# A change to a kernel

A Trainium2 kernel in raw Bass. Each change is traced through the code before it is run; then its result is given, and at the end why.

## The inputs

From the reference program:

~~~python
D_MODEL = 1024
BATCH = 1
SEQ = 256
DEPTH = 1
GRID_W = 64
CTX_LEN = 256
CHUNK = 128
RET_HEADS = 4
RET_DK = 128
RET_DV = 128
ML_HEADS = 4
ML_DH = 128
RET_W = RET_HEADS * RET_DK
RET_VW = RET_HEADS * RET_DV
ML_W = ML_HEADS * ML_DH
N_ML_GATES = 4 * ML_HEADS
FFN_HIDDEN = -((-8 * D_MODEL) // (3 * 256)) * 256
ROPE_BASE = 10000.0
EPS = 1e-6
IN_WIDTHS = (RET_W, RET_W, RET_VW, RET_VW, ML_W, ML_W, ML_W, ML_W, N_ML_GATES, D_MODEL, D_MODEL)
IN_COLS = sum(IN_WIDTHS)
DEPTH_2 = 2
NORM_EPS = 1e-6
NEG_INF = -1e30
A_HEADS = 8
A_KV_HEADS = 2
A_HEAD_DIM = 64
WINDOW = 128
A_BLOCK = 128
B_WIDTH = 512
B_GROUPS = 4
B_CHUNK = 128
C_HEADS = 8
C_Q_LORA = 384
C_KV_LORA = 256
C_NOPE = 64
C_ROPE = 32
C_V = 64
C_BLOCK = 128
D_WIDTH = 512
D_CONV = 3
N_EXPERTS = 16
EXPERT_FF = 1024
EC_FACTOR = 2
A_Q_W = A_HEADS * A_HEAD_DIM
A_KV_W = A_KV_HEADS * A_HEAD_DIM
EVEN_CTX_COLS = 2 * A_KV_W
EVEN_IN = EVEN_CTX_COLS + A_Q_W + 2 * B_WIDTH
EVEN_OUT = A_Q_W + B_WIDTH
def setup_inputs(seed=0):
    out = dict(first_inputs(seed))
    for name, value in second_inputs(seed + 1).items():
        if name != "x":
            out[name + "_2"] = value
    return out
def setup_inputs(seed=0):
    import zlib
    import numpy as np
    out = dict(_drawn_inputs(seed))
    spreads = {}
    factors = {'norm1_gain': 4.389,
     'norm2_gain': 7.098,
     'mod_b_2': 3.621,
     'norm2_g_2': 3.657,
     'ev_sink_2': 8.0,
     'ev_sgu_norm_g_2': 5.561,
     'ev_sgu_b_2': 2.891,
     'od_q_norm_g_2': 8.0,
     'od_w_uq_2': 2.916,
     'od_kv_norm_g_2': 8.0}
    for name, (base, spread) in spreads.items():
        noise = np.random.default_rng([zlib.crc32(name.encode()), seed]).standard_normal(out[name].shape)
        drawn = base * np.exp(spread * noise) if base else spread * noise
        out[name] = jnp.asarray(drawn.astype(out[name].dtype))
    for name, factor in factors.items():
        out[name] = (out[name] * factor).astype(out[name].dtype)
    return out
~~~

## The kernel

This version passes the check below. Parts that the changes do not touch are left out, as marked.

~~~python
from contextlib import ExitStack
import concourse.bass as bass
import numpy as np
from concourse import mybir
F32 = mybir.dt.float32
ACT = mybir.ActivationFunctionType
ALU = mybir.AluOpType
AX = mybir.AxisListType.X
P = 128
D = 1024
KD = D // P
N = 256
TC = N // P
HEADS = 4
# ... lines 15 to 17 left out
EARLY, SLOTS = 6, 7
# ... lines 19 to 24 left out
HD_SCALE = float(P) ** -0.5
C_ID, C_LE, C_GE, C_ONE, C_SWAP, C_SEL, C_IOTA, C_PICK, C_RT, C_END = 0, 128, 256, 384, 512, 640, 644, 676, 680, 714
R_TS, R_ST, R_T1, R_TR, R_COS, R_SIN, R_SF, R_SB, R_END = 0, 256, 512, 768, 1024, 1280, 1536, 1538, 1540
M_COS, M_SIN, M_SWAP, M_HI, M_LO, M_END = 0, 256, 512, 640, 768, 896
# ... lines 29 to 195 left out
    def new(self, job, late=False):
        assert job not in self.place, job
        if late:
            b, self.next_late = self.next_late, 4 + (self.next_late - 3) % 4
        else:
            b, self.next_bank = self.next_bank, (self.next_bank + 1) % 8
        self.turns[b] += 1
        self.place[job] = (b, self.turns[b])
        return self.turns[b]
    def at(self, job):
        return self.place[job]
    def bank(self, job):
        return self.banks[:, self.at(job)[0], :]
    def is_free(self, job):
        b, turn = self.at(job)
        return self.drained[b], turn - 1
    def fills(self, job):
        return self.filled[self.at(job)[0]], 1
    def is_filled(self, job):
        b, turn = self.at(job)
        return self.filled[b], turn
    def is_drained(self, job):
        b, turn = self.at(job)
        return self.drained[b], turn
class Lane:
    def __init__(self, jobs, own, flag):
        self.jobs, self.own, self.flag = jobs, own, flag
        self.n, self.raised, self.last = 0, {}, None
    def steps(self):
        self.n += 1
        self.last = (self.own, self.n)
        return self.own, 1
    def raises(self, name):
        self.raised[name] = self.raised.get(name, 0) + 1
        self.last = (self.flag(name), self.raised[name])
        return self.flag(name), 1
    def frees(self, job):
        self.last = self.jobs.is_drained(job)
        return self.last[0], 1
def two_blocks(nc, t, widths, out):
    with ExitStack() as ctx:
        def sb(name, cols):
            return ctx.enter_context(nc.sbuf_tensor(name, [P, cols], F32))
        semaphores = {}
        def flag(name):
            if name not in semaphores:
                semaphores[name] = ctx.enter_context(nc.semaphore(name))
            return semaphores[name]
        ring = ctx.enter_context(nc.sbuf_tensor("ring", [P, SLOTS, 4096], F32))
# ... lines 245 to 249 left out
        phase = sb("phase", R_END)
        vec = sb("vec", V_END)
        mod = ctx.enter_context(nc.sbuf_tensor("mod", [P, 3, 48, 2], F32))
        sil_c = ctx.enter_context(nc.sbuf_tensor("sil_c", [P, KD, 32], F32))
# ... lines 254 to 259 stand in the diff
        def carve(at, *shape):
            n = int(np.prod(shape))
            assert at + n <= 16384, (at, shape)
            v = arena[:, at:at + n]
            if len(shape) == 1:
                return v
            names = "abcd"[:len(shape)]
            return v.rearrange(f"p ({' '.join(names)}) -> p {' '.join(names)}",
                               **dict(zip(names[1:], shape[1:])))
# ... lines 269 to 271 left out
        swap128 = const[:, C_SWAP:C_SWAP + P]
# ... lines 273 to 295 left out
        rqT, mqT = carve(0, HEADS, N), carve(1024, HEADS, N)
        rg, mo = carve(2048, TC, 512), carve(3072, TC, 512)
        decay = carve(4096, HEADS, 512)
        rkT, mkT = carve(6160, HEADS, N), carve(7184, HEADS, N)
# ... lines 300 to 308 left out
        p_ret = ring[:, EARLY, 0:1024].rearrange("p (a n) -> p a n", a=2)
        q_ret = ring[:, EARLY, 1024:2048].rearrange("p (a d n) -> p a d n", a=2, d=2)
# ... lines 311 to 316 left out
        merged = carve(6160, KD, N)
        f_g = carve(6160, KF, N)
        f_sil = carve(12320, 2, N)
# ... lines 320 to 325 stand in the diff
        e_gain = carve(15360, 512)
        e_ws = carve(15872, 4, P)
        o_k, o_q, o_v = carve(0, AH, 512), carve(4096, AH, N), carve(6144, 4, 512)
# ... lines 329 to 334 left out
        tokens_of = carve(8192, 4, D)
# ... lines 336 to 341 left out
        def y_of(s, g):
            if g == 0:
                return hT[:].rearrange("p a b c -> p (a b c)")[:, 2048 * s + 1024:2048 * s + 2048]
            return carve(8192 + 2048 * ((g - 1) % 2) + 1024 * s, D)
# ... lines 346 to 368 left out
        rws = [phase[:, 1024 + P * l:1024 + P * l + P].rearrange("p (k e) -> p k e", e=E) for l in range(DEPTH2)]
# ... lines 370 to 375 left out
        place, before, landed = {}, {}, {}
# ... lines 377 to 398 left out
        jobs = Jobs(banks, filled, drained)
# ... lines 400 to 412 left out
        def flat(a):
            names = "abcd"[:len(a.shape) - 1]
            return a.rearrange(f"p {' '.join(names)} -> p ({' '.join(names)})") if len(names) > 1 else a
        def columns(a, n):
            return a.unsqueeze(2).broadcast_to((a.shape[0], a.shape[1], n))
        def over(a, n):
            return a.unsqueeze(1).broadcast_to((a.shape[0], n, a.shape[1]))
# ... lines 420 to 426 left out
        def _(eng):
            mm = nc.tensor.matmul
# ... lines 429 to 521 left out
            for n in ("rk", "rv", "mk", "mv"):
# ... lines 523 to 530 left out
                for c in range(TC):
                    job = f"x_{n}{c}"
# ... lines 533 to 542 left out
                if n == "rk":
# ... lines 544 to 550 left out
                    turn("gate_cols", [(64 * (2 * y + c), r[0:64, P * c:P * c + P])
                                       for y, r in enumerate((row_g, row_e)) for c in range(TC)]).then_inc(*jobs.fills("gate_cols"))
# ... lines 553 to 555 left out
                    mm(o[:, 0:64], mc[0:64, :].broadcast_to((64, P)), ident[0:64, 0:64], start=True, stop=True).then_inc(*jobs.fills("mc_rep"))
# ... lines 557 to 568 left out
            for d in range(2):
                for a in range(2):
                    job = f"s_ml{d}{a}"
                    if jobs.new(job) > 1:
                        eng.wait_ge(*jobs.is_free(job))
                    o = jobs.bank(job)
                    project([(o[:, 129 * j:129 * j + 129],
# ... lines 576 to 591 stand in the diff
                    job = f"x_{n}{c}"
                    if jobs.new(job) > 1:
                        eng.wait_ge(*jobs.is_free(job))
                    o = jobs.bank(job)
                    if n in ("rg", "mo"):
# ... lines 597 to 602 left out
            eng.wait_ge(flag("rope_ret"), 4)
            def ret_scores(h):
# ... lines 605 to 608 left out
                project([(o[:, N * s:N * s + N], [(rkT[:, h, P * s:P * s + P], rqT[:, h, :])])
# ... lines 610 to 781 left out
            def attention(tag, tiles, p, pT, scores, values):
                T = len(tiles)
                for i in range(T + PV_BEHIND):
                    if i < T:
# ... lines 786 to 790 left out
                        for y in range(2):
                            job = f"{tag}_s{i}{y}"
                            a, b = scores(s, c, j, y)
                            mm(jobs.bank(job)[:, 0:b.shape[-1]], a, b, start=True, stop=True).then_inc(*jobs.fills(job))
# ... lines 795 to 804 left out
                    if i >= PV_BEHIND:
# ... lines 806 to 814 left out
                        for q in range(kc):
                            for y in range(2):
                                mm(o[64 * y:64 * y + 64, P * c:P * c + P], values(s, q, j, y), pT[n % 2][:, y, q, :],
                                   start=(q == 0), stop=(q == kc - 1), skip_group_check=True)
                        eng.wait_ge(flag(f"reciprocal_{tag}"), n + 1)
                        for y in range(2):
                            ins = mm(o[64 * y:64 * y + 64, N + P * c:N + P * c + P],
# ... lines 822 to 836 left out
            for j in range(2):
                if jobs.new(f"e_q{j}") > 1:
                    eng.wait_ge(*jobs.is_free(f"e_q{j}"))
                even_q(j, 1)
            k_ins, v_ins = even_kv(0)
            k_ins.then_inc(*jobs.fills("e_k"))
            v_ins.then_inc(*jobs.fills("e_v"))
            used("ekv", "e_v")
            for j in range(4):
                job = f"e_q{j}"
                if j >= 2:
                    if jobs.new(job) > 1:
                        eng.wait_ge(*jobs.is_free(job))
                    even_q(j, 1)
# ... lines 851 to 870 stand in the diff
                    job = f"{n}{c}"
                    if jobs.new(job) > 1:
                        eng.wait_ge(*jobs.is_free(job))
# ... lines 874 to 879 left out
            eng.wait_ge(flag("rope_even"), 3)
            eng.wait_ge(*jobs.is_drained("e_v"))
            def routing_bias(l, streams):
# ... lines 883 to 887 left out
                mm(jobs.bank(job)[:, 0:m], ones, bias_part[:, 0:m], start=True, stop=True).then_inc(*jobs.fills(job))
            def routing_round(l, streams, a):
                for s in streams:
# ... lines 891 to 896 left out
                    for j in range(2):
                        mm(o[32 * j:32 * j + 32, 0:N], router_w[:, 2 * a + j, :], (xT, cT)[s][:, 2 * a + j, :],
                           start=(a == 0), stop=(a == 3), skip_group_check=True)
                    for j in range(2):
                        ins = mm(o[64 + 32 * j:96 + 32 * j, 0:N], ones[:, 0:32], hT[:, s, 2 * a + j, :],
# ... lines 902 to 904 left out
            def tokens_turned(l, s, c, a):
# ... lines 906 to 909 left out
                for j in range(4):
                    ins = mm(o[:, P * j:P * j + P], (xT, cT)[s][:, 4 * a + j, P * c:P * c + P], ident,
# ... lines 912 to 1202 left out
        def _(eng):
            def load(name):
# ... lines 1205 to 1209 left out
                if s == SLOTS + 1:
                    eng.dma_start(flat(cT[:]), src[:, 0:2048]).then_inc(arrived[s], 16)
                    eng.dma_start(flat(hT[:, 1]), src[:, 2048:4096]).then_inc(arrived[s], 16)
                elif s == SLOTS:
                    eng.dma_start(carve(4096, 4096), src).then_inc(arrived[s], 16)
                else:
                    eng.dma_start(ring[:, s, 0:cols], src).then_inc(arrived[s], 16)
            def release(name):
                gone = before[name]
                if gone is None:
                    if place[name] == EARLY:
                        eng.wait_ge(flag("mods_summed"), len(mod_order))
                elif gone in mod_order:
                    eng.wait_ge(flag("mods_summed"), mod_order.index(gone) + 1)
# ... lines 1224 to 1231 left out
            eng.dma_start(flat(cT[:]), t["ctx"]).then_inc(flag("ctx_in"), 16)
            eng.dma_start(flat(xT[:]), t["x"]).then_inc(flag("x_in"), 16)
# ... lines 1234 to 1236 left out
            eng.dma_start(phase[:], t["const_ret"]).then_inc(flag("ret_consts_in"), 16)
            eng.dma_start(flat(mg_w), t["gates"]).then_inc(flag("gate_weights_in"), 16)
            for name in names[4:]:
                if name in beside:
                    continue
                if before[name] == "m_up":
                    eng.wait_ge(*jobs.is_filled(last_job["m_up"]))
                    eng.dma_start(flat(cT[:]), t["ctx_2"]).then_inc(flag("ctx2_in"), 16)
                    eng.dma_start(phase[:, 0:M_END], t["const_even"]).then_inc(flag("even_consts_in"), 16)
                    eng.dma_start(e_gain, t["sgu_gain"].broadcast_to((P, 512))).then_inc(flag("gain_in"), 16)
                    eng.dma_start(flat(e_ws), t["sgu_w"]).then_inc(flag("ws_in"), 16)
                    eng.dma_start(phase[:, 1024:1024 + P * DEPTH2], t["router"]).then_inc(flag("router_in"), 16)
                if name == "x0_0":
                    eng.wait_ge(*jobs.is_filled("eu3"))
                    eng.dma_start(flat(e_bias), t["sgu_bias"].broadcast_to((P, 512))).then_inc(flag("bias_in"), 16)
                if name == "ock":
                    eng.wait_ge(flag("att_out_even"), 1)
                    eng.dma_start(phase[:, 0:M_END], t["const_odd"]).then_inc(flag("odd_consts_in"), 16)
# ... lines 1255 to 1265 left out
            for a in range(2):
                eng.wait_ge(flag("out_normed"), 4 * a + 4)
                eng.dma_start(out[:, 1024 * a:1024 * a + 1024],
                              flat(xT[:, 4 * a:4 * a + 4, :])).then_inc(flag("out_written"), 16)
# ... lines 1270 to 1274 left out
        def _(eng):
            act = Lane(jobs, flag("act_done"), flag)
            A = nc.scalar.activation
            def mod_copy(l, b):
                eng.wait_ge(*jobs.is_filled(f"mod_{l}{b}"))
                o = jobs.bank(f"mod_{l}{b}")
                A(modrow, o[:, :], ACT.Copy).then_inc(*act.frees(f"mod_{l}{b}"))
# ... lines 1282 to 1289 left out
            def stds(tag, s, width=N, n=D):
# ... lines 1291 to 1293 left out
                A(o[:, 0:width], o[:, 0:width], ACT.Sqrt, scale=1.0 / n, bias=eps).then_inc(*act.raises("std"))
            def affine(s, L, c, which, hname):
                for k in range(KD // 2):
                    ins = A(hT[:, s, k, :], hT[:, s, k, :], ACT.Identity, scale=gainA[:, s, k:k + 1],
                            bias=shift_of(L, which, c, k))
                ins.then_inc(*act.raises(hname))
            def scale_shift(tag, s, L, c, which, hname):
                for a in range(4):
                    eng.wait_ge(flag(f"{tag}_divided{s}"), a + 1)
                    A(hT[:, s, 2 * a, :], hT[:, s, 2 * a, :], ACT.Identity, scale=gainA[:, s, 2 * a:2 * a + 1],
# ... lines 1304 to 1306 left out
            for i, v in enumerate((V_C, V_CC, V_C2, V_CC2)):
# ... lines 1308 to 1320 left out
            def log_sigmoid_part(dst, x, flagged):
# ... lines 1322 to 1324 left out
                A(dst, dst, ACT.Exp, scale=-1.0).then_inc(*act.steps())
# ... lines 1326 to 1331 left out
            for i, s in enumerate((1, 0)):
                eng.wait_ge(flag("forget_rows"), i + 1)
                log_sigmoid_part(rL[0:64, :], rF[0:64, :], "log1p")
                eng.wait_ge(flag("stabilised"), i + 1)
                eng.wait_ge(*act.last)
                if s == 1:
# ... lines 1338 to 1343 stand in the diff
                        eng.wait_ge(*jobs.is_filled(f"c_rv{c}"))
                        o = jobs.bank(f"c_rv{c}")
                        A(vc_r[:, c, :], o[:, :], ACT.Copy).then_inc(*act.frees(f"c_rv{c}"))
                    if n == "mv":
                        eng.wait_ge(*jobs.is_filled(f"c_mv{c}"))
                        o = jobs.bank(f"c_mv{c}")
                        A(vc_m[:, c, :, 0:P], o[:, :].rearrange("p (h d) -> p h d", h=HEADS), ACT.Copy).then_inc(*act.frees(f"c_mv{c}"))
                for c in range(TC):
# ... lines 1352 to 1357 stand in the diff
                        A(rv[:, c, :], o[:, :], ACT.Copy).then_inc(*act.frees(job))
                    else:
                        A(mv[:, c, :, 0:P], o[:, :].rearrange("p (h d) -> p h d", h=HEADS), ACT.Copy).then_inc(*act.frees(job))
            eng.wait_ge(*jobs.is_filled("s_ml11"))
            eng.wait_ge(*act.last)
            for h in range(HEADS):
                A(decay[:, h, 0:N], phase[:, R_TS:R_TS + N], ACT.Exp, scale=lg[:, h:h + 1]).then_inc(*act.steps())
                ins = A(decay[:, h, N:2 * N], phase[:, R_ST:R_ST + N], ACT.Exp, scale=lg[:, 4 + h:5 + h])
                if h < HEADS - 1:
                    ins.then_inc(*act.steps())
            ins.then_inc(*act.raises("decays"))
            for n, dst in (("rq", rqT), ("mq", mqT)):
# ... lines 1370 to 1375 stand in the diff
                o = jobs.bank(f"x_rg{c}")
                A(rg[:, c, :], o[:, :], ACT.Silu).then_inc(*act.frees(f"x_rg{c}"))
            for c in range(TC):
                eng.wait_ge(*jobs.is_filled(f"x_mo{c}"))
                o = jobs.bank(f"x_mo{c}")
                A(mo[:, c, :], o[:, :], ACT.Sigmoid).then_inc(*act.frees(f"x_mo{c}"))
            def ret_decays(h):
                if h >= 2:
                    eng.wait_ge(*jobs.is_filled(f"ro{h - 2}"))
                for d in range(2):
                    eng.wait_ge(*act.last)
                    A(q_ret[:, h % 2, d, :], phase[:, (R_T1, R_TR)[d]:(R_T1, R_TR)[d] + N], ACT.Exp,
                               scale=lg[:, 4 * d + h:4 * d + h + 1]).then_inc(*act.raises("ret_decay"))
            def gate_copy(h):
                job = f"bg{h // 2}{h % 2}"
                eng.wait_ge(*jobs.is_filled(job))
                A(flat(sig_r[:, 2 * h:2 * h + 2, :]), jobs.bank(job)[:, :], ACT.Copy).then_inc(*act.frees(job))
            def ml_exps(h):
                if h >= 2:
                    eng.wait_ge(*jobs.is_filled(f"mo{h - 2}1"))
                for d in range(2):
# ... lines 1397 to 1400 left out
                    A(q_ml[:, h % 2, d, :], o[:, 0:N], ACT.Exp, scale=-1.0,
                                bias=mc_rep[:, 32 * d + h:32 * d + h + 1]).then_inc(*act.frees(job))
                    A(p_ml[:, h % 2, d, :], p_ml[:, h % 2, d, :], ACT.Exp, scale=-1.0).then_inc(*act.raises("ml_weighted"))
# ... lines 1404 to 1419 left out
            for m, y in enumerate((ret, ml)):
# ... lines 1421 to 1430 left out
                A(segs[:, 8 * m:8 * m + 8], segs[:, 8 * m:8 * m + 8], ACT.Sqrt, scale=1.0 / P, bias=eps).then_inc(*act.raises("head_std"))
            eng.wait_ge(*act.last)
            A(flat(sig_r), flat(sig_r), ACT.Sigmoid).then_inc(*act.raises("sig_r"))
            for b in (2, 3):
                for a in range(2):
# ... lines 1436 to 1438 left out
                    A(flat(sig_m[:, n:n + 2, :]), o[:, :], ACT.Sigmoid).then_inc(*act.frees(f"bg{b}{a}"))
            for m in range(2):
                for a in range(2):
                    eng.wait_ge(*jobs.is_filled(f"yT{m}{a}"))
                    o = jobs.bank(f"yT{m}{a}")
                    A(flat(yT[:, 4 * m + 2 * a:4 * m + 2 * a + 2, :]), o[:, :], ACT.Copy).then_inc(*act.frees(f"yT{m}{a}"))
# ... lines 1445 to 1461 left out
            def attention(tag, tiles, p, pT, scale, with_sink):
                T = len(tiles)
                for i in range(T + 2):
                    if i >= 2:
# ... lines 1466 to 1472 left out
                        for y in range(2):
                            job = f"{tag}_t{n}{y}"
                            eng.wait_ge(*jobs.is_filled(job))
                            A(pT[n % 2][:, y, 0:kc, :], jobs.bank(job)[:, 0:P * kc].rearrange("p (k n) -> p k n", n=P),
                              ACT.Copy).then_inc(*act.frees(job))
                    if i < T:
# ... lines 1479 to 1484 left out
                        for y in range(2):
                            job = f"{tag}_s{i}{y}"
                            eng.wait_ge(*jobs.is_filled(job))
                            A(p[:, i % 2, y, 0:w], jobs.bank(job)[:, 0:w], ACT.Exp, bias=a[:, 2 + y:3 + y], scale=scale,
                              accum_out=a[:, 4 + y:5 + y]).then_inc(*act.frees(job))
                    if tag == "oa" and i in CONV_AT:
# ... lines 1491 to 1493 left out
                        A(flat(o_hh[:, 2 * a:2 * a + 2, :]), o[:, :], ACT.Copy).then_inc(*act.frees(f"{n}{a}"))
# ... lines 1495 to 1497 left out
            eng.wait_ge(*jobs.is_filled("e_k"))
            o = jobs.bank("e_k")
            A(e_k, o[:, :], ACT.Copy).then_inc(*act.frees("e_k"))
            for j in range(4):
# ... lines 1502 to 1507 stand in the diff
                A(e_w[:, c, :], o[:, :], ACT.Gelu_apprx_tanh, accum_out=lnst[:, c, 0:1]).then_inc(*act.frees(f"ew{c}"))
            for c in range(4):
                eng.wait_ge(*jobs.is_filled(f"eu{c}"))
                o = jobs.bank(f"eu{c}")
                A(e_u[:, c, :], o[:, :], ACT.Gelu_apprx_tanh).then_inc(*act.frees(f"eu{c}"))
                if c == 0:
                    eng.wait_ge(flag("sgu_var"), 1)
                    eng.wait_ge(*act.last)
                    A(lnst[:, :, 2], lnst[:, :, 2], ACT.Sqrt, scale=1.0 / 512, bias=eps).then_inc(*act.raises("sgu_std"))
            attention("ea", EVEN_TILES, e_p, e_pT, 64.0 ** -0.5, True)
            def routed(l, streams, residuals):
# ... lines 1519 to 1527 left out
                A(rms4[:, 0:2 * ns], sums, ACT.Sqrt, scale=1.0 / D, bias=eps).then_inc(*act.raises("std"))
# ... lines 1529 to 1532 left out
                for s in streams:
                    for c in range(TC):
                        for a in range(2):
                            job = f"th{l}{s}{c}{a}"
                            eng.wait_ge(*jobs.is_filled(job))
                            A(tokens_of[:, 2 * s + c, 512 * a:512 * a + 512], jobs.bank(job)[:, :], ACT.Copy,
                              scale=rstd4[:, 2 * s + c:2 * s + c + 1]).then_inc(*act.frees(job))
                for s in streams:
                    four_by_act(l, s, 0)
            def four_by_act(l, s, quarter):
# ... lines 1543 to 1545 left out
                for j in range(4):
                    k = 4 + j
                    ins = A(gathered_four(l, s, quarter, k), o[:, P * j:P * j + P].rearrange("p (e m) -> p e m", e=4),
                            ACT.Identity, scale=gainA[:, s, k:k + 1], bias=shift_of(1 + l, 3, s, k))
# ... lines 1550 to 1559 left out
            def experts(l, G):
                W = FF // G
                streams = ((0, 1), (0,))[l]
                for e in range(E):
# ... lines 1564 to 1572 left out
                    A(x_gT[:, 0:W], banks[:, 2, 0:W], ACT.Copy).then_inc(flag("expert_gatedT"), 1)
# ... lines 1574 to 1597 left out
            for j in range(2):
                eng.wait_ge(*jobs.is_filled(f"ock{j}"))
                o = jobs.bank(f"ock{j}")
                A(o_ckv[:, j, :], o[:, :], ACT.Copy).then_inc(*act.frees(f"ock{j}"))
            eng.wait_ge(*jobs.is_filled("okr"))
            o = jobs.bank("okr")
            A(o_kr[64:96, :], o[64:96, :], ACT.Copy).then_inc(*act.frees("okr"))
            eng.wait_ge(*act.last)
            A(o_sq[:], o_ckv[:], ACT.Square).then_inc(*act.raises("sq_kv"))
            for j in range(3):
                eng.wait_ge(*jobs.is_filled(f"ocq{j}"))
                o = jobs.bank(f"ocq{j}")
                A(o_cq[:, j, :], o[:, 0:N], ACT.Copy).then_inc(*act.frees(f"ocq{j}"))
            for a in range(2):
                eng.wait_ge(*jobs.is_filled(f"ogb{a}"))
                o = jobs.bank(f"ogb{a}")
                A(flat(o_gb[:, 2 * a:2 * a + 2, :]), o[:, :], ACT.Copy).then_inc(*act.frees(f"ogb{a}"))
# ... lines 1615 to 1617 left out
            A(o[:, :], o[:, :], ACT.Sqrt, scale=1.0 / 256, bias=eps).then_inc(*act.raises("std"))
            eng.wait_ge(*act.last)
            A(flat(o_sq)[:, 0:768], flat(o_cq), ACT.Square).then_inc(*act.raises("sq_q"))
# ... lines 1621 to 1623 left out
            A(o[:, 0:N], o[:, 0:N], ACT.Sqrt, scale=1.0 / 384, bias=eps).then_inc(*act.raises("std"))
            for a in range(4):
                eng.wait_ge(*jobs.is_filled(f"ok{a}"))
                o = jobs.bank(f"ok{a}")
                A(o_k[0:64, 2 * a, :], o[0:64, :], ACT.Copy).then_inc(*act.steps())
                A(o_k[0:64, 2 * a + 1, :], o[64:128, :], ACT.Copy).then_inc(*act.frees(f"ok{a}"))
            for c in range(4):
                eng.wait_ge(*jobs.is_filled(f"ov{c}"))
                o = jobs.bank(f"ov{c}")
                A(o_v[:, c, :], o[:, :], ACT.Copy).then_inc(*act.frees(f"ov{c}"))
            for a in range(4):
                eng.wait_ge(*jobs.is_filled(f"oq{a}"))
                o = jobs.bank(f"oq{a}")
                A(flat(o_q[0:96, 2 * a:2 * a + 2, :]), o[0:96, :], ACT.Copy).then_inc(*act.frees(f"oq{a}"))
            for a in range(2):
                eng.wait_ge(*jobs.is_filled(f"ogc{a}"))
                o = jobs.bank(f"ogc{a}")
                A(flat(o_gc[:, 2 * a:2 * a + 2, :]), o[:, :], ACT.Copy).then_inc(*act.frees(f"ogc{a}"))
# ... lines 1642 to 1649 left out
        def _(eng):
# ... lines 1651 to 1714 left out
            def scale_shift(tag, s, src, L, which, hname):
                o = reciprocal_rms(f"{tag}_ss{s}")
                divided = flag(f"{tag}_divided{s}")
                def shifted(a):
                    k = 2 * a + 1
                    eng.wait_ge(divided, a + 1)
                    TS(hT[:, s, k, :], hT[:, s, k, :], gainA[:, s, k:k + 1], shift_of(L, which, s, k),
                       ALU.mult, ALU.add).then_inc(*dve.raises(hname))
# ... lines 1723 to 1737 left out
            def raise_after(name):
                eng.wait_ge(*dve.last)
                V.tensor_copy(small[:, 225:226], eps).then_inc(*dve.raises(name))
# ... lines 1741 to 1760 left out
            eng.wait_ge(flag("ret_consts_in"), 16)
# ... lines 1762 to 1770 left out
            TS(small[:, 104:120], small[:, 104:120], HD_SCALE, None, ALU.mult).then_inc(*dve.steps())
# ... lines 1772 to 1775 left out
            def gate_rows(s, which):
                eng.wait_ge(*jobs.is_filled(f"gates{s}"))
                o = jobs.bank(f"gates{s}")
                for y, r in enumerate((rI, rF)):
# ... lines 1780 to 1782 left out
                    TS(r[0:32, :], fwd(src), bias[0:32, :], None, ALU.add).then_inc(*dve.steps())
# ... lines 1784 to 1794 left out
                V.tensor_tensor_scan(rB[0:64, :], zero[0:64, :], rF[0:64, :], 0.0, ALU.add, ALU.add).then_inc(*dve.steps())
# ... lines 1796 to 1806 left out
            TS(rG[0:64, :], rG[0:64, :], total[0:64, :], None, ALU.add).then_inc(*dve.steps())
# ... lines 1808 to 1820 left out
            V.tensor_tensor_scan(rC[0:64, :], zero[0:64, :], rG[0:64, :], mc[0:64, :], ALU.add, ALU.max).then_inc(*dve.steps())
# ... lines 1822 to 1824 left out
            TT(rG[0:64, :], rB[0:64, :], rC[0:64, :], ALU.add).then_inc(*dve.raises("stabilised"))
# ... lines 1826 to 1832 left out
            TS(wcols[:], o[:, 0:128].rearrange("p (c n) -> p c n", c=TC)[:, :, 0:36], HD_SCALE, None,
# ... lines 1834 to 1840 left out
            raise_after("mc_rep")
            def ctx_keys(m, c):
                job = f"c_{('rk', 'mk')[m]}{c}"
# ... lines 1844 to 1862 left out
            for d in range(2):
                eng.wait_ge(*jobs.is_filled(f"s_ret{d}"))
                o = jobs.bank(f"s_ret{d}")
                V.tensor_copy(flat(s_ret[:, d, :, :]), o[:, :]).then_inc(*dve.frees(f"s_ret{d}"))
            for d in range(2):
                for a in range(2):
                    eng.wait_ge(*jobs.is_filled(f"s_ml{d}{a}"))
                    o = jobs.bank(f"s_ml{d}{a}")
                    V.tensor_copy(flat(s_ml[:, d, 2 * a:2 * a + 2, :]), o[:, 0:258]).then_inc(*dve.frees(f"s_ml{d}{a}"))
# ... lines 1872 to 1885 stand in the diff
                if h >= 2:
                    eng.wait_ge(*jobs.is_filled(f"ro{h - 2}"))
                eng.wait_ge(*jobs.is_filled(f"rs{h}"))
# ... lines 1889 to 1926 left out
            def ml_out(h):
                for c in range(TC):
# ... lines 1929 to 1942 left out
                    STT(y, o[:, 129:257], dn[:, i, 1:2], y, ALU.mult, ALU.add).then_inc(*dve.frees(job))
# ... lines 1944 to 1987 left out
            for b in range(KD):
                eng.wait_ge(*jobs.is_filled(f"fo{b}"))
                o = jobs.bank(f"fo{b}")
                STT(xT[:, b, :], o[:, 0:N], mod[:, 0, 40 + b, 0:1], xT[:, b, :], ALU.mult, ALU.add).then_inc(*dve.frees(f"fo{b}"))
# ... lines 1992 to 1997 left out
            def sgu_variance():
# ... lines 1999 to 2001 left out
                for c in range(4):
                    eng.wait_ge(*dve.last)
                    TS(e_w[:, c, :], e_w[:, c, :], lnst[:, c, 1:2], None, ALU.add).then_inc(*dve.steps())
# ... lines 2005 to 2015 left out
            def gated_unit(g):
# ... lines 2017 to 2022 left out
                TT(o3, o3, over(e_bias[:, g, :], 4), ALU.add).then_inc(*dve.steps())
                eng.wait_ge(*dve.last)
                TT(e_cat[:, 4 + g, :], o[:, :], e_u[:, g, :], ALU.mult).then_inc(*dve.frees(f"em{g}"))
            def attention(tag, tiles, scale, mask, with_sink, dst):
                T = len(tiles)
                for i in range(T + PV_BEHIND + 1):
# ... lines 2029 to 2039 left out
                    if i < T:
# ... lines 2041 to 2047 left out
                        for y in range(2):
                            eng.wait_ge(*jobs.is_filled(f"{tag}_s{i}{y}"))
                            o = jobs.bank(f"{tag}_s{i}{y}")
                            if mask and s == 0:
                                at, m = mask[c]
                                eng.wait_ge(*dve.last)
                                TT(o[:, at:at + P], o[:, at:at + P], m, ALU.add).then_inc(*dve.steps())
# ... lines 2055 to 2057 left out
                        if with_sink:
                            STT(a[:, 2:4], a[:, 0:2], -scale, neg_sink[:, j:j + 5:4], ALU.mult, ALU.min).then_inc(*dve.steps())
                            eng.wait_ge(*dve.last)
                            TT(a[:, 6:8], a[:, 2:4], sink[:, j:j + 5:4], ALU.add).then_inc(*dve.raises(f"neg_max_{tag}"))
                        else:
                            TS(a[:, 2:4], a[:, 0:2], -scale, None, ALU.mult).then_inc(*dve.raises(f"neg_max_{tag}"))
                    if 1 <= i <= T:
# ... lines 2065 to 2068 left out
                        if with_sink:
                            eng.wait_ge(*dve.last)
                            TT(a[:, 4:6], a[:, 4:6], a[:, 6:8], ALU.add).then_inc(*dve.steps())
# ... lines 2072 to 2077 left out
            V.tensor_copy(flat(e_v), o[:, :]).then_inc(*dve.frees("e_v"))
            eng.wait_ge(flag("even_consts_in"), 16)
            cosA, sinA = phase[:, M_COS:M_COS + N], phase[:, M_SIN:M_SIN + N]
            def rope_sum(job, x, j, count, name, rows=slice(0, P)):
                eng.wait_ge(*jobs.is_filled(job))
                o = jobs.bank(job)[rows, 0:N * j]
                if j == 2:
                    o2 = o.rearrange("p (j n) -> p j n", j=2)
                    eng.wait_ge(*dve.last)
                    TT(o2, o2, over(sinA[rows, :], 2), ALU.mult).then_inc(*dve.steps())
                else:
                    eng.wait_ge(*dve.last)
                    TT(o, o, sinA[rows, :], ALU.mult).then_inc(*dve.steps())
                    o2 = o
                eng.wait_ge(flag(f"cos_{name}"), count)
# ... lines 2093 to 2101 stand in the diff
            TS(neg_sink, sink, -1.0, None, ALU.mult).then_inc(*dve.steps())
            attention("ea", EVEN_TILES, 64.0 ** -0.5,
                      [(P, phase[:, M_HI:M_HI + P]), (0, phase[:, M_LO:M_LO + P])], True, e_cat)
            raise_after("att_out_even")
            def router_scaled(l, streams):
# ... lines 2107 to 2110 left out
                for s in streams:
# ... lines 2112 to 2115 left out
                    ins = V.tensor_reduce(bias_part[:, E * s:E * s + E], shifted_w[:, s].rearrange("p k e -> p e k"), AX, ALU.add)
# ... lines 2117 to 2124 left out
            for n in range(KD):
                eng.wait_ge(*jobs.is_filled(f"eo{n}"))
                o = jobs.bank(f"eo{n}")
                for s, x in enumerate((xT, cT)):
                    ins = STT(x[:, n, :], o[:, N * s:N * s + N], mod[:, 1, 16 + n, s:s + 1], x[:, n, :],
                              ALU.mult, ALU.add)
# ... lines 2131 to 2133 left out
            def routed(l, streams):
# ... lines 2135 to 2152 left out
                TT(by_stream, by_stream, bias, ALU.add).then_inc(*dve.steps())
# ... lines 2154 to 2159 left out
                V.tensor_reduce(mxr, by_tile, AX, ALU.add).then_inc(*dve.steps())
# ... lines 2161 to 2178 left out
                V.tensor_tensor_scan(counted[0:48, :], no[0:48, :], mk[0:48, :], 0.0, ALU.add, ALU.add).then_inc(*dve.steps())
# ... lines 2180 to 2228 left out
            def experts(l, G):
                W = FF // G
                streams = ((0, 1), (0,))[l]
                for e in range(E):
# ... lines 2233 to 2238 left out
                    for kind, s, *rest in late_work(l, e):
                        if kind == "GT":
# ... lines 2241 to 2243 left out
                            V.tensor_copy(flat(GT[s][:, rest[0]:rest[0] + 2, :]), o[:, :]).then_inc(*dve.frees(job))
# ... lines 2245 to 2299 left out
            TT(o[64:96, 0:N], o[64:96, 0:N], sinA[64:96, :], ALU.mult).then_inc(*dve.steps())
            eng.wait_ge(flag("cos_kr"), 1)
            eng.wait_ge(*dve.last)
            TT(o_kr[64:96, 0:N], o_kr[64:96, 0:N], o[64:96, 0:N], ALU.add).then_inc(*dve.frees("osk"))
            raise_after("kr_roped")
            eng.wait_ge(*dve.last)
            V.tensor_copy(o_k[64:96, 0:4, :], over(o_kr[64:96, :], 4)).then_inc(*dve.steps())
            raise_after("kr_copied")
            for a in range(4):
                rope_sum(f"osq{a}", o_q[0:96, 2 * a:2 * a + 2, :], 2, a + 1, "odd", slice(0, 96))
# ... lines 2310 to 2319 left out
        def _(eng):
# ... lines 2321 to 2333 left out
            for i, (n, x) in enumerate((("rk", rkT), ("rq", rqT))):
                if n == "rq":
# ... lines 2336 to 2338 left out
                    G.tensor_tensor(left, left, over(tri_le, HEADS), ALU.mult).then_inc(*pool.steps())
                    eng.wait_ge(*pool.last)
                    G.tensor_tensor(right, right, over(tri_ge, HEADS), ALU.mult).then_inc(*pool.steps())
                    eng.wait_ge(*pool.last)
                    G.tensor_tensor(left, left, right, ALU.add).then_inc(*pool.steps())
# ... lines 2344 to 2350 stand in the diff
            eng.wait_ge(flag("rope_ret"), 4)
            for h in range(HEADS):
                for d in range(2):
                    eng.wait_ge(flag("ret_decay"), 2 * h + d + 1)
                    G.tensor_tensor(q_ret[:, h % 2, d, :], q_ret[:, h % 2, d, :], rqT[:, h, :], ALU.mult).then_inc(*pool.raises("ret_q"))
                for d in range(2):
                    eng.wait_ge(flag("ml_weighted"), 2 * h + d + 1)
                    w = p_ml[:, h % 2, d, :].rearrange("p (b n) -> p b n", n=P)[:, 0:3:2, :]
                    G.tensor_tensor(w, w, over((tri_le, tri_ge)[d], 2), ALU.mult).then_inc(*pool.raises("ml_masked"))
# ... lines 2360 to 2363 left out
            G.tensor_tensor(ml, ml, mo, ALU.mult).then_inc(*pool.raises("ml_gated"))
            for n in range(KD):
                eng.wait_ge(*jobs.is_drained(f"up{n}"))
# ... lines 2367 to 2376 stand in the diff
            eng.wait_ge(*jobs.is_filled("osk"))
            G.tensor_tensor(o_kr[64:96, 0:N], o_kr[64:96, 0:N], cosA[64:96, :], ALU.mult).then_inc(*pool.raises("cos_kr"))
            eng.wait_ge(flag("kr_roped"), 1)
            eng.wait_ge(*pool.last)
            G.tensor_copy(o_k[64:96, 4:8, :], over(o_kr[64:96, :], 4)).then_inc(*pool.raises("kr_copied_by_pool"))
            for a in range(4):
# ... lines 2383 to 2385 left out
                G.tensor_tensor(x, x, over(cosA[0:96, :], 2), ALU.mult).then_inc(*pool.raises("cos_odd"))
# ... lines 2387 to 2391 left out
            for c in range(4):
# ... lines 2393 to 2397 left out
                G.tensor_tensor(out3[:, c, 1:N], out3[:, c, 1:N], o_hh[:, c, 0:N - 1], ALU.add).then_inc(*pool.steps())
# ... lines 2399 to 2401 left out
                G.tensor_tensor(out3[:, c, 0:N - 1], out3[:, c, 0:N - 1], o_hh[:, c, 1:N], ALU.add).then_inc(*pool.steps())
# ... lines 2403 to 2425 left out
~~~

## The check

Each version is built for the chip and then run in the instruction-level simulator with its race detector on. The run must end, and the outputs must be finite and agree with the reference within bounds. A version can fail by a data race, a semaphore race, a deadlock, NaN or inf, wrong values, a read of memory that it has not written, or a refusal by the build. The simulator fills memory that was never written with NaN and refuses most reads of bytes that still belong to an earlier tile.

## Change 1, to the kernel above

~~~diff
--- before.py
+++ after.py
@@ -254,6 +254,8 @@
         modrow = ring[:, EARLY, 1024:1536]
         sil_rows = {0: ring[:, EARLY, 0:D], 2: ring[:, EARLY, 2 * D:3 * D], 3: ring[:, EARLY, 3 * D:4 * D]}
         mod_junk = ring[:, EARLY, 0:D]
+        ret_swapped = {"rk": ring[:, EARLY, D:2 * D].rearrange("p (a n) -> p a n", a=2),
+                       "rq": ring[:, EARLY, 0:D].rearrange("p (a n) -> p a n", a=2)}
         small = sb("small", 232)
         router_w = ctx.enter_context(nc.sbuf_tensor("router_w", [P, KD, 32], F32))
         banks = ctx.enter_context(nc.psum_tensor("banks", [P, 8, 512], F32))
@@ -320,6 +322,7 @@
         e_k, e_q, e_v = carve(0, 512), carve(512, 4, 512), carve(2560, 4, P)
         e_u, e_w = carve(3072, 4, 512), carve(5120, 4, 512)
         e_p = carve(7168, 2, 2, 512)
+        e_swapped = carve(7168, 5, N)
         e_cat = carve(9216, KD, 512)
         e_pT = [carve(13312 + 1024 * i, 2, 4, P) for i in range(2)]
         e_bias = hctx.rearrange("p k n -> p (k n)")[:, 512:1024].rearrange("p (g n) -> p g n", g=4)
@@ -576,16 +579,6 @@
                                       [(k_src[1][d][:, c, P * h:P * h + P], vc_m[:, c, h, :])
                                        for c in range(TC)]) for j, h in enumerate((2 * a, 2 * a + 1))]).then_inc(*jobs.fills(job))
             for n in ("rq", "mq", "rg", "mo"):
-                if n == "rg":
-                    for m, x in (("rk", rkT), ("rq", rqT)):
-                        for a in range(2):
-                            eng.wait_ge(*jobs.is_drained(f"x_{m}{a}"))
-                            job = f"swap_{m}{a}"
-                            if jobs.new(job) > 1:
-                                eng.wait_ge(*jobs.is_free(job))
-                            o = jobs.bank(job)
-                            mm(o[:, :], swap128, x[:, 2 * a:2 * a + 2, :].rearrange("p a n -> p (a n)"),
-                                    start=True, stop=True).then_inc(*jobs.fills(job))
                 eng.wait_ge(*arrives(n))
                 w = slot(n, 512)
                 for c in range(TC):
@@ -851,20 +844,6 @@
                 even_q(j, 0).then_inc(*jobs.fills(job))
             used("eq", job)
             for n in ("ew", "eu"):
-                if n == "eu":
-                    eng.wait_ge(flag("even_consts_in"), 16)
-                    swapA = phase[:, M_SWAP:M_SWAP + P]
-                    eng.wait_ge(*jobs.is_drained("e_k"))
-                    if jobs.new("esw0") > 1:
-                        eng.wait_ge(*jobs.is_free("esw0"))
-                    o = jobs.bank("esw0")
-                    mm(o[:, 0:N], swapA, e_k[:, 0:N], start=True, stop=True).then_inc(*jobs.fills("esw0"))
-                    for a in range(2):
-                        eng.wait_ge(*jobs.is_drained(f"e_q{2 * a + 1}"))
-                        if jobs.new(f"esw{a + 1}") > 1:
-                            eng.wait_ge(*jobs.is_free(f"esw{a + 1}"))
-                        o = jobs.bank(f"esw{a + 1}")
-                        mm(o[:, :], swapA, e_q[:, 2 * a:2 * a + 2, 0:N], start=True, stop=True).then_inc(*jobs.fills(f"esw{a + 1}"))
                 eng.wait_ge(*arrives(n))
                 w = slot(n, 512)
                 for c in range(4):
@@ -1338,6 +1317,10 @@
                     A(rC[0:64, :], rG[0:64, :], ACT.Exp, bias=neg_mc[0:64, :]).then_inc(*act.raises("row_exp"))
                 else:
                     A(rG[0:64, :], rG[0:64, :], ACT.Exp, scale=-1.0).then_inc(*act.raises("row_exp"))
+            def turned_halves(n, a, o, scale):
+                y = ret_swapped[n][:, a, :]
+                A(y[0:64, :], o[64:128, :], ACT.Copy, scale=scale)
+                A(y[64:128, :], o[0:64, :], ACT.Copy, scale=scale).then_inc(*act.raises(f"ret_swapped_{n}"))
             for n, dst in (("rk", rkT), ("rv", rv), ("mk", mkT), ("mv", mv)):
                 for c in range(TC):
                     if n == "rv":
@@ -1352,6 +1335,8 @@
                     job = f"x_{n}{c}"
                     eng.wait_ge(*jobs.is_filled(job))
                     o = jobs.bank(job)
+                    if n == "rk":
+                        turned_halves(n, c, o, HD_SCALE)
                     if n[1] == "k":
                         A(flat(dst[:, 2 * c:2 * c + 2, :]), o[:, :], ACT.Copy, scale=HD_SCALE).then_inc(*act.frees(job))
                     elif n == "rv":
@@ -1370,6 +1355,9 @@
                 for c in range(TC):
                     eng.wait_ge(*jobs.is_filled(f"x_{n}{c}"))
                     o = jobs.bank(f"x_{n}{c}")
+                    if n == "rq":
+                        eng.wait_ge(flag("mods_summed"), 8)
+                        turned_halves(n, c, o, 1.0)
                     A(flat(dst[:, 2 * c:2 * c + 2, :]), o[:, :], ACT.Copy).then_inc(*act.frees(f"x_{n}{c}"))
             for c in range(TC):
                 eng.wait_ge(*jobs.is_filled(f"x_rg{c}"))
@@ -1502,6 +1490,16 @@
                 eng.wait_ge(*jobs.is_filled(f"e_q{j}"))
                 o = jobs.bank(f"e_q{j}")
                 A(e_q[:, j, :], o[:, :], ACT.Copy).then_inc(*act.frees(f"e_q{j}"))
+            eng.wait_ge(*act.last)
+            for i in range(4):
+                r, x = 32 * i, 32 * (i ^ 1)
+                ins = A(e_swapped[r:r + 32, 0, :], e_k[x:x + 32, 0:N], ACT.Copy)
+            ins.then_inc(*act.raises("even_swapped"))
+            for a in range(2):
+                for i in range(4):
+                    r, x = 32 * i, 32 * (i ^ 1)
+                    ins = A(e_swapped[r:r + 32, 2 * a + 1:2 * a + 3, :], e_q[x:x + 32, 2 * a:2 * a + 2, 0:N], ACT.Copy)
+                ins.then_inc(*act.raises("even_swapped"))
             for c in range(4):
                 eng.wait_ge(*jobs.is_filled(f"ew{c}"))
                 o = jobs.bank(f"ew{c}")
@@ -1872,14 +1870,14 @@
             mod_sum("c", 11)
             for i, (n, x) in enumerate((("rk", rkT), ("rq", rqT))):
                 for a in range(2):
-                    job = f"swap_{n}{a}"
-                    eng.wait_ge(*jobs.is_filled(job))
-                    o = jobs.bank(job)
+                    eng.wait_ge(flag(f"ret_swapped_{n}"), a + 1)
+                    o = ret_swapped[n][:, a, :]
+                    o2 = o.rearrange("p (j n) -> p j n", j=2)
                     eng.wait_ge(*dve.last)
-                    TT(o[:, :].rearrange("p (j n) -> p j n", j=2), o[:, :].rearrange("p (j n) -> p j n", j=2), over(phase[:, R_SIN:R_SIN + N], 2), ALU.mult).then_inc(*dve.steps())
+                    TT(o2, o2, over(phase[:, R_SIN:R_SIN + N], 2), ALU.mult).then_inc(*dve.steps())
                     eng.wait_ge(flag("rope_cos"), 2 * i + a + 1)
                     eng.wait_ge(*dve.last)
-                    TT(flat(x[:, 2 * a:2 * a + 2, :]), flat(x[:, 2 * a:2 * a + 2, :]), o[:, :], ALU.add).then_inc(*dve.frees(job))
+                    TT(flat(x[:, 2 * a:2 * a + 2, :]), flat(x[:, 2 * a:2 * a + 2, :]), o, ALU.add).then_inc(*dve.steps())
                     raise_after("rope_ret")
             eng.wait_ge(flag("decays_whole"), 1)
             def ret_weights(h):
@@ -2093,9 +2091,15 @@
                 eng.wait_ge(*dve.last)
                 TT(x, x, o2, ALU.add).then_inc(*dve.frees(job))
                 raise_after(f"rope_{name}")
-            rope_sum("esw0", e_k[:, 0:N], 1, 1, "even")
-            for a in range(2):
-                rope_sum(f"esw{a + 1}", e_q[:, 2 * a:2 * a + 2, 0:N], 2, a + 2, "even")
+            for a, x in enumerate((e_k[:, 0:N].unsqueeze(1), e_q[:, 0:2, 0:N], e_q[:, 2:4, 0:N])):
+                eng.wait_ge(flag("even_swapped"), a + 1)
+                o = e_swapped[:, 2 * a - 1 if a else 0:2 * a + 1, :]
+                eng.wait_ge(*dve.last)
+                TT(o, o, over(sinA, 2 if a else 1), ALU.mult).then_inc(*dve.steps())
+                eng.wait_ge(flag("cos_even"), a + 1)
+                eng.wait_ge(*dve.last)
+                TT(x, x, o, ALU.add).then_inc(*dve.steps())
+                raise_after("rope_even")
             sgu_variance()
             sgu_scaled()
             eng.wait_ge(*dve.last)
@@ -2344,7 +2348,8 @@
                     eng.wait_ge(*pool.last)
                     G.tensor_copy(right, left).then_inc(*pool.raises("decays_whole"))
                 for a in range(2):
-                    eng.wait_ge(*jobs.is_filled(f"swap_{n}{a}"))
+                    eng.wait_ge(*jobs.is_drained(f"x_{n}{a}"))
+                    eng.wait_ge(flag("ret_consts_in"), 16)
                     eng.wait_ge(*pool.last)
                     G.tensor_tensor(x[:, 2 * a:2 * a + 2, :], x[:, 2 * a:2 * a + 2, :],
                                               over(phase[:, R_COS:R_COS + N], 2), ALU.mult).then_inc(*pool.raises("rope_cos"))
@@ -2367,10 +2372,10 @@
                 G.tensor_tensor(merged[:, n, :], merged[:, n, :], sig_m[:, n, :], ALU.add).then_inc(*pool.raises("merged"))
             eng.wait_ge(flag("even_consts_in"), 16)
             cosA = phase[:, M_COS:M_COS + N]
-            eng.wait_ge(*jobs.is_filled("esw0"))
+            eng.wait_ge(flag("even_swapped"), 1)
             G.tensor_tensor(e_k[:, 0:N], e_k[:, 0:N], cosA, ALU.mult).then_inc(*pool.raises("cos_even"))
             for a in range(2):
-                eng.wait_ge(*jobs.is_filled(f"esw{a + 1}"))
+                eng.wait_ge(flag("even_swapped"), a + 2)
                 x = e_q[:, 2 * a:2 * a + 2, 0:N]
                 G.tensor_tensor(x, x, over(cosA, 2), ALU.mult).then_inc(*pool.raises("cos_even"))
             eng.wait_ge(flag("odd_consts_in"), 16)
~~~

### Trace

1. Hunks, in order.
 - `ret_swapped`: "rk" is ring slot EARLY columns 1024:2048, "rq" is columns 0:1024, each [P, 2, 512].
 - `e_swapped = carve(7168, 5, N)`: arena 7168:8448, inside `e_p` (7168:9216).
 - PE: jobs `swap_rk0/1`, `swap_rq0/1` and their waits `is_drained(x_rk*/x_rq*)` are removed.
 - PE: `esw0..2` are removed, with the waits on `even_consts_in`, `e_k`, `e_q1` and `e_q3` drained.
 - ScalarE: `turned_halves` raises `ret_swapped_rk` and `ret_swapped_rq` twice each; rq first waits for `mods_summed` 8.
 - ScalarE: twelve 32-partition copies raise `even_swapped` three times.
 - VectorE: both ropes read the SBUF copies; `frees` becomes `steps`.
 - GpSimd: cosine waits move to `x_{n}{a}` drained plus `ret_consts_in`, and to `even_swapped`.

2. Are the half turns legal and complete? `y[0:64]` takes `o[64:128]` and `y[64:128]` takes `o[0:64]`, 512 columns each, all at legal starts. The unchanged `A(o_k[0:64, 2 * a + 1, :], o[64:128, :], ...)` is the same kind of move. Scale HD_SCALE matches the one given to rkT, and 1.0 matches rqT. The contents of `swap128` are not printed, so a sign inside that matrix cannot be excluded; a sine table carrying the sign fits.

3. Count of `ret_swapped_rk`: c=0 gives 1, c=1 gives 2; VectorE waits for a+1 = 1, 2. rq is the same. The first of the two copies carries no increment, but ScalarE's queue is strict FIFO and the second copy raises the flag. The main copy then frees the PSUM bank after both reads, so PE cannot overwrite it early.

4. GpSimd multiplies rkT in place. Who else still reads it raw? The swap matmul did, and it is gone. The new `is_drained(x_rk{a})` comes from the copy writing rkT, so the product starts on whole data. `ret_consts_in` 16 covers R_COS, which the removed swap fill no longer covers indirectly. VectorE adds after `rope_cos` 2*i+a+1: 1, 2, 3, 4. PE still waits `flag("rope_ret"), 4` before scores. These orders hold.

5. Can `mods_summed` 8 deadlock? ScalarE waits before draining x_rq0. VectorE must reach its eighth sum; `mod_sum("c", 11)` stands just before the rope and after the `s_ml` copies. Those need PE jobs issued before x_rq. The body of `mod_sum` and the length of `mod_order` are left out; 8 fits the last of the sums for the `a` blocks. Nothing printed makes those sums depend on x_rq being drained, so no cycle appears. That wait also guards columns 0:1024, where `mod_junk` and `sil_rows[0]` live.

6. Does rk's region meet `modrow` (1024:1536)? ScalarE writes modrow in `mod_copy`; its readers and call sites are left out. No decision rests here.

7. Next owner of 0:1024 is `p_ret`, used from `ret_weights` on VectorE, after VectorE's own rope. Its later steps come after the `rope_ret` raises, each of which waits `dve.last`. That half is ordered.

8. Next owner of 1024:2048 is `q_ret = ring[:, EARLY, 1024:2048]`. Its writer is ScalarE: `A(q_ret[:, h % 2, d, :], ...)` in `ret_decays`. For h=0, d=0 this is columns 1024:1280; h=0, d=1 is 1280:1536. These are exactly `ret_swapped["rk"][:, 0, :]`, which VectorE multiplies by sine in place and then reads for the addition. For h=1 the columns 1536:2048 are `["rk"][:, 1, :]`. Does ScalarE wait for VectorE's use? In `ret_decays`, h < 2 skips the `ro` wait and leaves `eng.wait_ge(*act.last)`, which is ScalarE's own last increment, x_mo1's drain if this call comes first. No `rope_ret` wait is printed on ScalarE.

9. Could an order arrive indirectly? ScalarE has passed `is_filled("x_mo1")`. PE fills it after its bank's earlier occupant is drained. The printed jobs ahead are x_rq0, x_rq1, x_mq0, x_mq1, x_rg0, x_rg1, x_mo0, x_mo1. With eight banks in turn, x_mo1 follows s_ml11, which VectorE drains before `mod_sum("c", 11)` and before the rope. The removed swap jobs had also tied PE to VectorE; they are gone. `mods_summed` 8, if the last sum, likewise precedes the rope. GpSimd's `rope_ret` wait comes before it multiplies q_ret, but on the printed lines ScalarE's first q_ret write waits for nothing that GpSimd signals behind it, so it does not guard ScalarE. VectorE's addition can be held back further by `rope_cos`. Before the change the rope data were in PSUM, so q_ret had no such reader and needed no such wait.

10. What could still close it: lines 1404 to 1419, where `ret_decays` is called, are left out. A preceding `gate_copy` or `ml_exps` whose PE job follows PE's `rope_ret` 4 wait would order the write. The printed lines show none.

11. Even part: is 7168:8448 free when written? The previous `f_g` spans 6160:11792, read by the down projection. That is in the `fo` jobs, ahead of the xT update and the e_k projection, and ScalarE has waited e_k and e_q3 filled. `e_w` ends at 5120+2048 = 7168, so there is no overlap.

12. Indices: i=0..3 gives r = 0, 32, 64, 96 and x = 32, 0, 96, 64, the half swap in 64-wide heads. Slots are 0, then 1:3, then 3:5; VectorE's `2 * a - 1 if a else 0:2 * a + 1` gives 0:1, 1:3, 3:5. Shapes are [P,1,256] and [P,2,256] on both sides. `act.last` covers e_q3's copy, and e_k's copy is earlier in the same queue.

13. GpSimd waits `even_swapped` 1, 2, 3 before its in-place products, so the raw reads are finished. VectorE waits `cos_even` 1, 2, 3. ScalarE's first `e_p` write needs `ea_s0` filled, and PE waits `rope_even` 3 before scores, so reusing 7168 is closed, unlike q_ret.

14. Weighing: shapes, counts and the even path hold. The leading fault is ScalarE's q_ret write for heads 0 and 1 against VectorE's multiply and read of `ret_swapped["rk"]`, with no ordering on the printed lines. A detector would be expected to report it before any wrong value matters. The doubt is the hidden call site; a sign in the swap matrix is a smaller one. The forecast is a data race.

Verdict before the run: it fails with a data race (chance of passing: 42 in 100).

### Result

The version failed with a data race.

~~~text
RaceCondition: Single-core race (core 0)
WRITE(ring) without proper synchronization with prior op READ(ring) which is DVE instruction #162, but this WRITE is only synchronized with DVE instructions through #155.
Prior Instruction I-8428 : DVE TensorTensor wait:S[dve_done]>=97 out=[dt.float32@arena_set+6160:[[16384, 128], [1, 512]]] in=[dt.float32@arena_set+6160:[[16384, 128], [1, 512]], dt.float32@ring_set+25600:[[28672, 128], [1, 512]]] op=AluOpType.add  update:S[dve_done]++1
Current Instruction I-7043 : ACT Activation wait:S[psum_drained_2]>=7 out=[dt.float32@ring_set+25600:[[28672, 128], [1, 256]]] in=[dt.float32@phase_set+512:[[1540, 128], [1, 256]], 0, dt.float32@small_set+8:[[232, 128], [1, 1]], 0] func=ActivationFunctionType.Exp  update:S[ret_decay]++1
~~~

## Trying a fix

Steps 8 and 9 found it: ACT I-7043 writes `q_ret` head 0 at `ring_set+25600`, which DVE I-8428 still reads as `ret_swapped["rk"]` half 0. DVE is ordered only through #155, not #162. `ret_decays` must wait for `rope_ret` 1 for head 0, and can wait for 2 for head 1.

~~~diff
--- before.py
+++ after.py
@@ -1369,4 +1369,6 @@
                 A(mo[:, c, :], o[:, :], ACT.Sigmoid).then_inc(*act.frees(f"x_mo{c}"))
             def ret_decays(h):
+                if h < 2:
+                    eng.wait_ge(flag("rope_ret"), h + 1)
                 if h >= 2:
                     eng.wait_ge(*jobs.is_filled(f"ro{h - 2}"))
~~~

Each `rope_ret` count is raised after `dve.last`, the addition that reads the matching half, so heads 0 and 1 are both ordered. The rope needs `ret_swapped_*`, `rope_cos` and earlier sums; ScalarE's printed inputs to them precede this call, so a deadlock is unlikely. The even path and the shifted bank order have not been shown to run, and hidden lines or a sign in the swap matrix could still fail. A pass is more likely than not. Chance of passing: 77 in 100.

The patched version passed the check.

The run confirms that the two waits remove the reported race, and that the rest of the change passes with them; the patched version was not run on a chip. The patch cures the fault with no more order for head 0 than it needs. ScalarE's first `q_ret` writes, and whatever stands behind them in its queue, no longer overlap the rk additions that those writes wait for. That the sums need no later ScalarE work was partly a guess at left-out lines; the run bears it out.

## Why change 1 failed

The deciding rule is that a write must be ordered after earlier reads of the same bytes on another engine; it comes from the message. In the passing kernel the swapped halves lived in PSUM, so no rope read touched `q_ret` and `ret_decays` needed no such wait.

A chip would be exposed too: the Trainium skill's architecture overview calls unsynced concurrent access a real hazard. Whether the timing loses there is not run.

The trace in hindsight. The forecast was right, and step 8 decided it. The message's "only synchronized with DVE instructions through #155" settles step 10's doubt: nothing on the left-out lines ordered the write after the read.

Step 5's "8 fits the last of the sums" and step 9's "if the last sum" are guesses on left-out lines, and step 7 rests on the left-out body of `ret_weights`. The pass of the patched version settles the sign doubt of step 2, the deadlock doubt of step 5, the `modrow` overlap that step 6 left open and the even path of steps 11 to 13, in the simulator. Step 14 names heads 0 and 1; the message shows only head 0, d = 0, against the addition.

To carry over. When intermediate data move from PSUM into SBUF columns that a later tile reuses, check that the next writer of those columns is ordered after the last reader, by its own wait or through a chain of other waits, including on the first trips where a reuse wait such as `if h >= 2` is skipped.
